# A change to a kernel

A Trainium2 kernel in raw Bass. Each change is traced through the code before it is run; then its result is given, and at the end why.

## The inputs

From the reference program:

~~~python
D_MODEL = 1024
BATCH = 1
SEQ = 128
DEPTH = 1
DEC_BATCH = 1
DEC_SEQ = 512
PAST_LEN = 128
GRID_W = 64
H_ATT = 8
HEAD_DIM = 64
D_ATT = H_ATT * HEAD_DIM
D_HYENA = 512
D_MIX = D_ATT + D_HYENA
D_IN = 3 * D_ATT + 3 * D_HYENA
NA_ROWS = 8
NA_COLS = 16
Q_BLOCK = 128
SHORT_CONV = 3
FILTER_BANDS = 16
EMB_DIM = 1 + 2 * FILTER_BANDS
FILTER_FF = 64
DECAY_TARGET = 1e-2
FAST_DECAY_PCT = 0.3
SLOW_DECAY_PCT = 1.5
MIN_DECAY = math.log(DECAY_TARGET) / SLOW_DECAY_PCT
MAX_DECAY = math.log(DECAY_TARGET) / FAST_DECAY_PCT
N_GROUPS = 4
EXPERTS_PER_GROUP = 4
N_EXPERTS = N_GROUPS * EXPERTS_PER_GROUP
TOP_K = 2
D_EXPERT = 512
N_MOD = 6
EPS = 1e-6
NEG_INF = -1e30
kernel_name = "hybrid_na_hyena_hmoe_diffusion_step"
f32 = jnp.float32
~~~

The reference program's inputs, by name, type and shape:

~~~text
x_prompt: float32 [1, 128, 1024]
x_sample: float32 [1, 512, 1024]
cache_k: float32 [1, 1, 128, 8, 64]
cache_v: float32 [1, 1, 128, 8, 64]
c: float32 [1, 1024]
c_ctx: float32 [1024]
w_ada: float32 [1, 1024, 6144]
b_ada: float32 [1, 6144]
norm1_g: float32 [1, 1024]
w_in: float32 [1, 1024, 3072]
rpb: float32 [1, 8, 15, 31]
conv_w: float32 [1, 3, 1536]
conv_b: float32 [1, 1536]
filt_w1: float32 [1, 33, 64]
filt_b1: float32 [1, 64]
filt_w2: float32 [1, 64, 64]
filt_b2: float32 [1, 64]
filt_w3: float32 [1, 64, 1024]
filt_freq: float32 [1, 64]
hyena_skip: float32 [1, 512]
gnorm_att: float32 [1, 512]
gnorm_hyena: float32 [1, 512]
w_out: float32 [1, 1024, 1024]
norm2_g: float32 [1, 1024]
router_grp_w: float32 [1, 1024, 4]
router_grp_b: float32 [1, 4]
router_exp_w: float32 [1, 1024, 16]
router_exp_b: float32 [1, 16]
w_gate: float32 [1, 16, 1024, 512]
w_up: float32 [1, 16, 1024, 512]
w_down: float32 [1, 16, 512, 1024]
final_g: float32 [1024]
~~~

## The kernel

This version passes the check below. Parts that the changes do not touch are left out, as marked.

~~~python
import math
from contextlib import ExitStack
import numpy as np
import concourse.bass as bass
from concourse import mybir
F32 = mybir.dt.float32
F16 = mybir.dt.float16
F32R = mybir.dt.float32r
I32 = mybir.dt.int32
U32 = mybir.dt.uint32
ALU = mybir.AluOpType
ACT = mybir.ActivationFunctionType
AX = mybir.AxisListType.X
P = 128
D = 1024
KT = D // P
LAT, CTX = 512, 128
TOK = LAT + CTX
NT = TOK // P
CT = NT - 1
H, DH = 8, 64
CH = 512
CB = CH // P
GRID_W, NA_ROWS, NA_COLS = 64, 8, 16
ROWS = LAT // GRID_W
FF, EMB = 64, 33
NG, EPG = 4, 4
NE = NG * EPG
FE = 512
# ... lines 30 to 36 left out
QW = 1024
# ... lines 38 to 63 left out
def fillers_out(v):
    if v == LATE_STEP:
        return []
# ... lines 67 to 72 stand in the diff
    def add(name, eng, bank=None):
        if bank is None:
            bank = turn[0] % 6
            turn[0] += 1
        jobs.append((name, bank, eng))
# ... lines 78 to 85 left out
        if layer == 0:
            add(("ckT",), "act")
# ... lines 88 to 105 stand in the diff
        for cb in range(CB):
            add(("hy", c, cb), "act")
# ... lines 108 to 123 stand in the diff
            add((c, cb), "act")
            if cb % 2:
# ... lines 126 to 169 left out
    add(("total",), "dve", 6)
    return jobs
# ... lines 172 to 183 stand in the diff
         (("ada", 2, 1), 3), (("ada", 2, 2), 2), (("ada", 2, 3), 3), (("wout", 0), 1), (("wout", 1), 2)]
CHUNKS = [c for c, _ in LOADS]
IN_SLOT = [s for _, s in LOADS]
NRING = 4
NCH = len(CHUNKS)
CHUNK = {c: i for i, c in enumerate(CHUNKS)}
ARRIVED = [16 * IN_SLOT[:i + 1].count(IN_SLOT[i]) for i in range(NCH)]
# ... lines 191 to 200 stand in the diff
    for c in CHUNKS:
        if c[0] == "ada":
            out.append(("ada", c[1]) if c[2] == ADA_PARTS - 1 else None)
        elif c[0] == "tables":
# ... lines 205 to 213 left out
def program(nc, a, outs):
    ctx = ExitStack()
    with ctx:
        def sb(name, shape, dt=F32):
            return ctx.enter_context(nc.sbuf_tensor(name, shape, dt))
        def sem(name):
            return ctx.enter_context(nc.semaphore(name))
# ... lines 221 to 239 left out
        slot = [part(f"slot{i}", kb, [P, 4 * QW], F32)[:, :] for i, kb in enumerate(slot_kb)]
# ... lines 241 to 243 left out
        big = sb("big", [P, 198 * KB])
        def at(kb, *shape):
            n = int(np.prod(shape))
            v = big[:, int(kb * KB):int(kb * KB) + n]
            if len(shape) == 1:
                return v
            names = "abcd"[:len(shape)]
            return v.rearrange(f"p ({' '.join(names)}) -> p {' '.join(names)}",
                               **{x: s for x, s in zip(names[1:], shape[1:])})
# ... lines 253 to 265 stand in the diff
        ustrip = at(104, CB, UW)
        z = at(114.25, CB, UW)
        x0 = at(124.5, CB, UW)
# ... lines 269 to 275 stand in the diff
        sq = at(167, CB, TOK)
        t1 = at(0, 2, TOK)
        QT, KTt = at(134.75, CB, TOK), at(124.5, CB, TOK)
        V = at(114.25, NT, CH)
        nkb = at(188, CH)
        base = at(147, H, NA_ROWS, 3 * NA_COLS)
# ... lines 282 to 314 left out
        mcol = sb("mcol", [P, 2, KT, 2])
# ... lines 316 to 327 left out
        iota = sb("iota", [P, P + 1], F16)
# ... lines 329 to 332 left out
        zeros = dftp[:, 0, :]
# ... lines 334 to 373 left out
        wp_high, wp_low = sem("w_in_high_ok"), sem("w_in_low_ok")
# ... lines 375 to 382 stand in the diff
        b_in = [sem(f"b_ada_in{i}") for i in range(ADA_GROUPS)]
# ... lines 384 to 390 left out
        sin_arg, sin_ok = sem("sin_arg"), sem("sin_ok")
# ... lines 392 to 398 stand in the diff
        kv_out = sem("kv_out")
# ... lines 400 to 439 left out
        strip_ok, fold_ok = sem("strip_ok"), sem("fold_ok")
        y_cp = sem("y_copied")
        f_rt, f_ok, f_out = sem("f_rt"), sem("f_ok"), sem("f_out")
        def full(eng, *name):
            eng.wait_ge(pe_full, JOB[name] + 1)
            return bank[JOBS[JOB[name]][1]]
        def have(eng, *name):
            eng.wait_ge(drained[JOBS[JOB[name]][2]], ORD[name])
        def drain(ins, *name):
            return ins.then_inc(drained[JOBS[JOB[name]][2]], 1)
# ... lines 450 to 452 left out
        def win_high(act, c, r):
            i = PROJ[c][1]
            act.wait_ge(chunk_in[IN_SLOT[i]], ARRIVED[i])
            act.copy(WP[c][r][:, :], slot[IN_SLOT[i]][:, r * QW:(r + 1) * QW]).then_inc(wp_high, 1)
        def win_low(dve, c, r):
            i = PROJ[c][1]
            dve.wait_ge(wp_high, 4 * c + r + 1)
            dve.tensor_tensor(WL[IN_SLOT[i]][:, r, :], slot[IN_SLOT[i]][:, r * QW:(r + 1) * QW],
                              WP[c][r][:, :].bitcast(F32), ALU.subtract).then_inc(wp_low, 1)
# ... lines 462 to 489 left out
        def turned_half(eng, copy, b, g):
# ... lines 491 to 493 left out
            drain(copy(turned_to(b)[:, 4 * g:4 * g + 4, :].rearrange("p a b -> p (a b)"), bk[:, :]), "xrT", b, g)
        def turned_x(act, b):
            for g in range(2):
# ... lines 497 to 508 stand in the diff
        @block.sync
        def _(sp):
            sp.dma_start(net, a["net"]).then_inc(in_mlp, 16)
            sp.dma_start(mw3.rearrange("p a n -> p (a n)"), a["w3"]).then_inc(in_w3, 16)
            def load_chunk(i):
# ... lines 514 to 520 left out
                src = chunk_src(CHUNKS[i])
                if len(src.shape) == 2:
# ... lines 523 to 533 stand in the diff
            for i in range(4, NCH - 1):
                load_chunk(i)
            full(sp, "V", NT - 1)
            sp.dma_start(x, a["x"].rearrange("(t p) n -> p t n", p=P)).then_inc(in_x, 16)
            load_chunk(NCH - 1)
            sp.wait_ge(zeros_ok, 1)
            sp.dma_start(y_dram.rearrange("(p a) (b n) -> p (a b) n", p=P, n=P),
                         zeros.unsqueeze(1).broadcast_to([P, 2 * TOK * D // P // P, P])).then_inc(table_zero, 16)
# ... lines 542 to 634 left out
        def _(pool):
            n_chain = [0]
            def link(ins):
                n_chain[0] += 1
                ins.then_inc(pool_chain, 1)
                pool.wait_ge(pool_chain, n_chain[0])
            pool.memset(scond[:, :, :], 0.0).then_inc(scond_ok, 1)
# ... lines 642 to 647 stand in the diff
                                    base=0, pattern=[[1, P]], channel_multiplier=-1))
            pool.memset(over[:, :], 0).then_inc(consts_ok, 1)
            pool.dma_start(rw[:, :, :], a["rw"].rearrange("(k p) n -> p k n", p=P)).then_inc(in_small, 16)
            pool.dma_start(rb[:, :], a["rb"].partition_broadcast(P)).then_inc(in_small, 16)
            pool.dma_start(iota[:, :], a["iota"]).then_inc(in_small, 16)
            pool.dma_start(tid[:, :], a["tid"]).then_inc(in_small, 16)
            pool.dma_start(maskb[:, :, :], a["maskb"]).then_inc(in_small, 16)
            have(pool, "invp")
            pool.memset(zeros, 0.0).then_inc(zeros_ok, 1)
            for r in range(ROWS):
                pool.dma_start(base[r * NA_COLS:(r + 1) * NA_COLS].rearrange("p h r c -> p h (r c)"),
                               a["rpb"][:, :, (NA_ROWS - 1 - r) * 3 * NA_COLS:(2 * NA_ROWS - 1 - r) * 3 * NA_COLS])\
                    .then_inc(in_base, 16)
            link(pool.memset(Tm, 0.0))
            pool.wait_ge(in_small, 5 * 16)
            pool.wait_ge(in_base, 16 * ROWS)
# ... lines 664 to 666 left out
            def bias(u):
# ... lines 668 to 680 left out
            def add_up(f):
                _, b, n = f
                if ADDED[f] == 1:
                    pool.wait_ge(in_x, 16)
                have(pool, *f)
                cols = slice(n * 512, (n + 1) * 512)
                pool.tensor_tensor(x[:, b, cols], x[:, b, cols], wtmp[:, (ADDED[f] - 1) % 2, :], ALU.add).then_inc(wt2_ok, 1)
# ... lines 688 to 759 left out
        def _(act):
            n_chain = [0]
            def link(ins):
                n_chain[0] += 1
                ins.then_inc(act_chain, 1)
                act.wait_ge(act_chain, n_chain[0])
            act.dma_start(cond[:, :, :], a["cond"]).then_inc(in_cond, 16)
            act.dma_start(craw, a["ck"]).then_inc(in_ctx, 16)
# ... lines 768 to 773 left out
            act.wait_ge(in_cond, 16)
            act.wait_ge(scond_ok, 1)
            act.activation(scond[:, :, 0:2], cond[:, :, :], ACT.Silu).then_inc(cond_ok, 1)
            for layer in range(2):
                n = (FF, P)[layer]
                for i, (lo, hi) in enumerate(((0, LAT), (LAT, TOK))):
                    act.wait_ge(sin_arg, 2 * layer + i + 1)
                    act.activation(mh[layer][0:n, lo:hi], mtmp[0][0:n, lo:hi], ACT.Sin, scale=TURN).then_inc(sin_ok, 1)
# ... lines 782 to 787 stand in the diff
                                    accum_out=ss[:, 0, t:t + 1]))
            act.wait_ge(consts_ok, 2)
            act.activation(ss[:, 1, :], ss[:, 0, :], ACT.Sqrt, bias=epsb[:, :]).then_inc(x_rt, 1)
# ... lines 791 to 802 stand in the diff
            for k in range(1, KT, 2):
# ... lines 804 to 809 stand in the diff
                ins = act.activation(hT[:, k, LAT:TOK], b[:, j * P:(j + 1) * P], ACT.Identity, scale=mcol[:, 0, k, 1:2],
                                     bias=mcol[:, 1, k, 1:2])
            drain(ins, "xTp", 1)
            for k in range(KT):
                have(act, "xT", k)
                act.copy(hTh[:, k, 0:LAT], hT[:, k, 0:LAT]).then_inc(hTh_ok, 1)
                if k in (1, 3):
                    win_high(act, 0, 2 + k // 2)
# ... lines 818 to 823 stand in the diff
            def conv_input(c, cb):
                b = full(act, "hy", c, cb)
# ... lines 826 to 829 left out
                dst = ustrip[:, cb, 1:1 + LAT].rearrange("p (r b c) -> p b r c", r=ROWS, c=NA_COLS)
                drain(act.copy(dst[:, 0:CT - 1], b[:, 0:FRONT].rearrange("p (b r c) -> p b r c", r=ROWS, c=NA_COLS)), "hy", c, cb)
# ... lines 832 to 835 left out
            def conv_rest(c, pair):
                two = slice(2 * pair, 2 * pair + 2)
                b = full(act, "hyp", c, pair)[:, :].rearrange("p (a n) -> p a n", a=2)
                dst = ustrip[:, two, 1:1 + LAT].rearrange("p a (r b c) -> p b a r c", r=ROWS, c=NA_COLS)
                act.copy(dst[:, CT - 1], b[:, :, 0:P].rearrange("p a (r c) -> p a r c", c=NA_COLS))
                drain(act.copy(ustrip[:, two, LAT + 2:LAT + 2 + CTX], b[:, :, P:P + CTX]), "hyp", c, pair)
                have(act, "hyp", c, pair)
                for d in range(2 * pair, 2 * pair + 2):
                    dst = (z[:, d], ctmp[:, d % 2], x0[:, d])[c][:, 0:UW - 3]
                    if c == 1 and d >= 2:
# ... lines 846 to 853 stand in the diff
                for pair in range(2):
# ... lines 855 to 857 left out
            for t in range(NT):
                b = full(act, "zT", t)
# ... lines 860 to 876 stand in the diff
                    act.activation(sq[:, cb, :], hyoT[:, cb, :], ACT.Square).then_inc(hsq_ok, 1)
# ... lines 878 to 883 stand in the diff
                    drain(act.activation(dst[:, cb, 0:FRONT], b[:, 0:FRONT], ACT.Copy, scale=scale), ch, cb)
                    if ch == "k":
                        win_high(act, 5, cb)
# ... lines 887 to 889 left out
                    drain(act.activation(dst[:, cb - 1:cb + 1, FRONT:TOK], b[:, :].rearrange("p (a n) -> p a n", a=2), ACT.Copy,
                                         scale=scale), ch + "p", cb // 2)
                if ch == "q":
# ... lines 893 to 901 left out
                    act.dma_start(cv, a["cv"]).then_inc(in_ctx, 16)
            for t in range(NT):
                b = full(act, "V", t)
                drain(act.copy(V[:, t, :], b[:, :]), "V", t)
            b = full(act, "nk")
            drain(act.copy(nkb, b[:, :]), "nk")
            have(act, "nk")
            act.dma_start(outs["v"], V[:, CT, :]).then_inc(kv_out, 16)
# ... lines 910 to 920 left out
            def probs_turned(u):
# ... lines 922 to 925 left out
                drain(act.copy(PT[:, u % 2, 0:nk, :].rearrange("p a b -> p (a b)"), b[:, 0:nk * P]), "pt", u)
# ... lines 927 to 933 left out
            def last_x1_square(half, dst, done):
                act.wait_ge(x1_ok, half + 1)
                act.activation(sq_out[:, half * 512:(half + 1) * 512], x[:, NT - 1, half * 512:(half + 1) * 512], ACT.Square,
                               scale=1.0 / 32.0, accum_out=dst).then_inc(done, 1)
# ... lines 938 to 1056 left out
            with act.If(v > 0):
                act.wait_ge(yL_ok, 2 * KEPT)
                act.wait_ge(f_sum, 2 * NT)
                for s in range(KEPT):
                    act.copy(yout[:, s, :], x[:, 0, :]).then_inc(y_cp, 1)
# ... lines 1062 to 1065 left out
        def _(dve):
            n_chain = [0]
            def link(ins):
                n_chain[0] += 1
                ins.then_inc(dve_chain, 1)
                dve.wait_ge(dve_chain, n_chain[0])
            dve.memset(epsb[:, :], EPS).then_inc(consts_ok, 1)
            dve.wait_ge(in_mlp, 16)
            def ada(g):
# ... lines 1075 to 1079 left out
                drain(dve.tensor_tensor(m, b[:, :], b_buf[g], ALU.add), "ada", g)
# ... lines 1081 to 1087 left out
            for layer in range(2):
                n = (FF, P)[layer]
                for i, (lo, hi) in enumerate(((0, LAT), (LAT, TOK))):
# ... lines 1091 to 1094 left out
                    drain(dve.tensor_scalar(v, b[0:n, 0:hi - lo], mlp_c[0:n, layer:layer + 1], turns[0:n, :],
# ... lines 1096 to 1099 left out
                    if layer:
                        link(last)
                        last = dve.memset(mtmp[0][FF:P, lo:lo + 1], 0.0)
                    last.then_inc(sin_arg, 1)
# ... lines 1104 to 1123 stand in the diff
            mc = b[:, :].rearrange("p (q v h r) -> p v h q r", q=4, v=2, r=QUAD)
            for v, dst in ((0, mcol[:, 1]), (1, mraw)):
                ins = dve.tensor_copy(dst.rearrange("p (h q) c -> p h q c", q=4), mc[:, v, :, :, 0:2])
            drain(ins, "mcol")
            have(dve, "mcol")
            dve.scalar_tensor_tensor(out=mcol[:, 0], in0=mraw, scalar=1.0,
# ... lines 1130 to 1136 stand in the diff
                dve.tensor_tensor(hTl[part], hT[part], hTh[part].bitcast(F32), ALU.subtract).then_inc(hTl_ok, 1)
            for k in range(0, KT, 2):
                b = full(dve, "xT", k)
                drain(dve.tensor_scalar(hT[:, k, 0:LAT], b[:, :], mcol[:, 0, k, 0:1], mcol[:, 1, k, 0:1],
# ... lines 1141 to 1147 left out
            drain(ins, "xTp", 0)
            for r in range(4):
                if r:
                    win_low(dve, 0, r)
# ... lines 1152 to 1160 stand in the diff
                    win_low(dve, c + 1, r)
                for cb in range(CB):
                    n += 1
                    dst = (z[:, cb], ctmp[:, cb % 2], x0[:, cb])[c][:, 0:UW - 3]
                    w = cwb[:, HYROW[c], cb, :]
                    dve.wait_ge(tap_ok, n)
# ... lines 1167 to 1171 left out
                    if c == 1:
                        dve.tensor_tensor(z[:, cb, 0:UW - 3], z[:, cb, 0:UW - 3], dst, ALU.mult).then_inc(z_ok, 1)
# ... lines 1174 to 1180 left out
            drain(dve.tensor_tensor(Kp[:, 1, :], re[:, :], Kp[:, 1, :], ALU.mult), "ufp", 0)
            drain(dve.tensor_tensor(Kp[:, 0, :], im[:, :], Kp[:, 0, :], ALU.mult), "ufp", 1)
# ... lines 1183 to 1191 stand in the diff
                link(dve.tensor_tensor(ytmp[:, 1], si, ki, ALU.mult))
                dve.tensor_tensor(ki, sr, ki, ALU.mult)
                link(dve.tensor_tensor(kr, si, kr, ALU.mult))
                dve.tensor_tensor(sr, ytmp[:, 0], ytmp[:, 1], ALU.subtract)
                link(dve.tensor_tensor(si, ki, kr, ALU.add))
                dve.tensor_tensor(K[:, kt, 0], SD[:, kt, 0], SD[:, kt, 1], ALU.add)
                dve.tensor_tensor(K[:, kt, 1], SD[:, kt, 0], SD[:, kt, 1], ALU.subtract).then_inc(y_ok, 1)
                dve.wait_ge(y_ok, kt + 2)
# ... lines 1200 to 1203 left out
            for cb in range(CB):
                b = full(dve, "inv", cb)
                by_parity = "p (m a) -> p m a"
                drain(dve.scalar_tensor_tensor(out=t1[:, cb % 2, 0:LAT].rearrange(by_parity, a=2),
# ... lines 1208 to 1220 left out
            drain(ins, "invp")
            have(dve, "invp")
            for cb in range(CB):
                dve.tensor_tensor(hyoT[:, cb, LAT:TOK], t1[:, cb % 2, cb // 2 * P:cb // 2 * P + P],
                                  x0[:, cb, LAT + 1:LAT + 1 + CTX], ALU.mult).then_inc(hyo_ok, 1)
# ... lines 1226 to 1231 left out
            drain(dve.tensor_copy(ss[:, 5, :], b[:, 0:NT]), "hst")
# ... lines 1233 to 1271 left out
                drain(dve.tensor_copy(ss[:, 3, b:b + 1], bk[:, b:b + 1]), "ast", b)
# ... lines 1273 to 1279 left out
            def shifted_half(b, g):
                cols = slice(g * 512, (g + 1) * 512)
# ... lines 1282 to 1314 left out
            def weighted(f):
# ... lines 1316 to 1321 left out
                cols = slice(n * 512, (n + 1) * 512)
# ... lines 1323 to 1603 left out
        def _(pe):
            def open_bank(*name):
                j = JOB[name]
                prev = [q for q in range(j) if JOBS[q][1] == JOBS[j][1]]
                if prev:
                    have(pe, *JOBS[prev[-1]][0])
                return bank[JOBS[j][1]]
            def close(ins):
                ins.then_inc(pe_full, 1)
            def group(out, terms, start=True):
                for i, (l, r) in enumerate(terms):
                    ins = pe.matmul(out, l, r, start=(i == 0), stop=(i == len(terms) - 1))
                return ins
            def chunk(c):
                i = CHUNK[c]
                pe.wait_ge(chunk_in[IN_SLOT[i]], ARRIVED[i])
                return slot[IN_SLOT[i]]
            def turn(out, src):
                return pe.transpose(out, src, ident[:, :])
            pe.wait_ge(consts_ok, 2)
            def ada(g, part):
# ... lines 1625 to 1635 left out
            pe.wait_ge(in_mlp, 16)
            for layer in range(2):
# ... lines 1638 to 1644 left out
                if layer == 0:
                    pe.wait_ge(in_ctx, 16)
# ... lines 1647 to 1653 left out
            for t in range(NT):
                if t in (0, CT):
                    pe.wait_ge(sin_ok, 3 + t // CT)
                for d in range(2):
                    b = open_bank("filt", t, d)
                    close(pe.matmul(b[:, :], mh[1][:, t * P:(t + 1) * P], mw3[:, d, :], start=True, stop=True))
                if t == 1:
                    ada(0, 1)
            def context(jobp, tile_p):
# ... lines 1663 to 1698 stand in the diff
                for i, (u, v) in enumerate(((0, 0), (0, 1), (1, 0))):
# ... lines 1700 to 1707 left out
            def win_parts(c, k, lo, hi):
                cols = slice(k % 2 * 512 + lo, k % 2 * 512 + hi)
# ... lines 1710 to 1724 left out
            def project_first():
                banks = [open_bank("hy", 0, cb) for cb in range(CB)]
                for k in range(KT):
# ... lines 1728 to 1730 left out
                    for cb in range(CB):
                        ins = products(banks[cb][:, 0:FRONT], win_parts(0, k, cb * P, (cb + 1) * P), input_parts(k, 0, FRONT),
# ... lines 1733 to 1738 stand in the diff
                    bp = open_bank("hyp", 0, cb // 2)
                    ins = split_group(bp[:, cb % 2 * rest:(cb % 2 + 1) * rest],
                                      [(win_parts(0, k, cb * P, (cb + 1) * P), input_parts(k, FRONT, TOK)) for k in range(KT)])
# ... lines 1742 to 1745 left out
            for c in range(1, 3):
                project(("hy", c), ("hyp", c), c)
                if c == 1:
                    ada(1, 1)
                    ada(1, 2)
# ... lines 1751 to 1766 stand in the diff
            for cb in range(CB):
# ... lines 1768 to 1774 stand in the diff
            for cb in range(CB):
                ins = group(b[:, cb * P:(cb + 1) * P], [(Kp[:, ri, cb * P:(cb + 1) * P], dftp[:, 2 + ri, :])
                                                        for ri in range(2)])
# ... lines 1778 to 1798 left out
            pe.wait_ge(in_ctx, 32)
# ... lines 1800 to 1821 left out
            def values(v):
# ... lines 1823 to 1827 left out
                for j in range(1 + len(kts)):
                    for u in heads(v):
                        h = u % H
                        cols = slice(h * DH, (h + 1) * DH)
# ... lines 1832 to 1938 left out
            def step(p, i, s, m=None):
# ... lines 1940 to 1942 left out
                for w, freed in ((0, sil_ok), (1, hid_ok)):
# ... lines 1944 to 1946 left out
                    for r in range(4):
                        pe.wait_ge(low_ok[w], n * 4 + (r + 1))
                        for k in range(2):
                            cols = slice(k * FE, (k + 1) * FE)
# ... lines 1951 to 1962 left out
                if m != 0:
# ... lines 1964 to 1967 left out
                    for f in range(FE // P):
# ... lines 1969 to 1971 left out
                        for half in range(2):
                            cols = slice(half * 512, (half + 1) * 512)
# ... lines 1974 to 2020 left out
            with pe.If(v > 0):
                pe.wait_ge(f_mul, 2 * NT)
                with pe.Fori(1, NT + 1) as p:
                    one_pass(p)
# ... lines 2025 to 2042 stand in the diff
        th = 2 * np.pi * ((2 * k + 1) * n % (4 * L)) / (4 * L)
# ... lines 2044 to 2055 stand in the diff
    for kind, b in enumerate((0, 1, LAT // P - 1)):
        for p in range(P):
            qc = b * NA_COLS + p % NA_COLS
            cs = min(max(qc - NA_COLS // 2, 0), GRID_W - NA_COLS)
# ... lines 2060 to 2066 stand in the diff
        "tid": (np.arange(NT)[None, :] * P + np.arange(P)[:, None] - BASE).astype(np.float16),
    }
def kernel(**inp):
# ... lines 2070 to 2072 left out
    def cols(v):
# ... lines 2074 to 2079 left out
    latent = g["x_sample"][0].reshape(ROWS, CT, NA_COLS, D).transpose(1, 0, 2, 3).reshape(LAT, D)
    taps = np.stack([*g["conv_w"][0], g["conv_b"][0]], 0)
# ... lines 2082 to 2088 stand in the diff
    net[:, TOK + 3 * FF:TOK + 3 * FF + 3] = np.tile(np.stack([g["filt_b1"][0], g["filt_b2"][0], g["filt_freq"][0]], 1), (2, 1))
    arrays = {
        "x": np.concatenate([latent, g["x_prompt"][0]], 0),
# ... lines 2092 to 2098 left out
        "net": net, "w3": np.tile(np.concatenate([g["filt_w3"][0][:, :CH], g["filt_w3"][0][:, CH:]], 0), (1, 2)),
# ... lines 2100 to 2118 left out
~~~

## The check

Each version is built for the chip and then run in the instruction-level simulator with its race detector on. The run must end, and the outputs must be finite and agree with the reference within bounds. A version can fail by a data race, a semaphore race, a deadlock, NaN or inf, wrong values, a read of memory that it has not written, or a refusal by the build. The simulator fills memory that was never written with NaN and refuses most reads of bytes that still belong to an earlier tile. The race detector takes semaphore waits and drains, with what follows from them, as order. Queue order serves between TensorE's matmuls and transposes, except in the row-tile case below; on another engine it does not order a compute instruction's write after an earlier compute instruction's read, whatever the distance. It also counts as data races, when nothing orders them, two engines on one PSUM bank and 32-partition quadrant, reads included; two matmuls from different row tiles of one tiling mode into one bank and quadrant; and two Pool instructions in which different Q7 cores both read or both write the same 16 partitions, the cores being counted from each operand's start partition. A wait on an engine's compute instruction covers its earlier compute instructions. Most reads of SBUF or PSUM bytes last written under another tensor's name are refused, padding included.

## Change 1, to the kernel above

~~~diff
--- before.py
+++ after.py
@@ -67,6 +67,7 @@
     return (FILL[v - 1] if v == LATE_STEP + 1 else []) + FILL.get(v, [])
 def stat_of(v):
     return v // PAIRS - 1 if v > PAIRS and v % PAIRS == 2 and v // PAIRS <= NT else None
+PHASES = (2, 0, 3, 1)
 def psum_jobs():
     jobs = []
     turn = [0, 0]
@@ -88,18 +89,18 @@
     for t in range(NT):
         for d in range(2):
             add(("filt", t, d), "dve")
-    for kt in range(2):
-        for par in (1, 0):
-            for ri in range(2):
-                add(("kf", kt, ri, par), "act" if par else "dve")
-            if (kt, par) == (0, 0):
-                add(("ada", 0), "dve", 7)
-            if (kt, par) == (1, 1):
-                add(("mcol",), "dve", 6)
-    for k in range(KT):
+    for par in (1, 0):
+        add(("kf", 0, 0, par), "act" if par else "dve")
+    add(("ada", 0), "dve", 7)
+    for k in range(2):
+        add(("xT", k), "act" if k % 2 else "dve")
+    add(("mcol",), "dve", 6)
+    for k in range(2, KT):
         add(("xT", k), "act" if k % 2 else "dve")
     for g in range(2):
         add(("xTp", g), "act" if g else "dve")
+    for par in (1, 0):
+        add(("kf", 0, 1, par), "act" if par else "dve", 7 - par)
     for ri in range(2):
         add(("kfp", ri), "act")
     for c in range(3):
@@ -108,16 +109,18 @@
             if cb % 2 and c > 0:
                 add(("hyp", c, cb // 2), "act")
         if c == 0:
+            for ri in range(2):
+                for par in (1, 0):
+                    add(("kf", 1, ri, par), "act" if par else "dve", 7 - par)
             for pair in range(2):
                 add(("hyp", c, pair), "act")
     for t in range(NT):
         add(("zT", t), "act")
     for ri in range(2):
         add(("ufp", ri), "dve")
-    for kt in range(2):
-        for par in (1, 0):
-            for ri in range(2):
-                add(("uf", kt, ri, par), "act" if par else "dve")
+    for ri in range(2):
+        for r in PHASES:
+            add(("uf", ri, r), "act" if r >= 2 else "dve")
     add(("ada", 1), "dve", 7)
     for c in "qk":
         for cb in range(CB):
@@ -172,12 +175,13 @@
 JOBS = psum_jobs()
 JOB = {name: i for i, (name, _, _) in enumerate(JOBS)}
 ORD = {}
-LATER = {("ast", NT - 1): ("wa", NT - 1, 0)}
+LATER = {("ast", NT - 1): ("wa", NT - 1, 0), ("mcol",): ("xT", 0), ("kf", 1, 0, 1): ("hy", 0, 0),
+         **{("hy", 0, cb): ("hy", 0, cb + 1) for cb in range(CB - 1)}}
 for _name, _bank, _eng in JOBS:
     if _name not in LATER.values():
-        for _n in (_name, LATER.get(_name)):
-            if _n is not None:
-                ORD[_n] = 1 + sum(1 for n in ORD if JOBS[JOB[n]][2] == _eng)
+        while _name is not None:
+            ORD[_name] = 1 + sum(1 for n in ORD if JOBS[JOB[n]][2] == _eng)
+            _name = LATER.get(_name)
 LOADS = [(("ada", 0, 0), 0), (("ada", 0, 1), 1), (("ada", 0, 2), 2), (("ada", 0, 3), 3), (("win", WVH), 0),
          (("win", WX1), 1), (("win", WX0), 2), (("ada", 1, 0), 3), (("ada", 1, 1), 3), (("ada", 1, 2), 0),
          (("win", WQ), 1), (("tables",), 3), (("ada", 1, 3), 2), (("win", WK), 2), (("ada", 2, 0), 1), (("win", WV), 1),
@@ -191,10 +195,12 @@
 ESLOTS = 6
 ESLOT = [1, 2, 0, 3, 4, 5]
 PROJ = [(w, CHUNK[("win", w)]) for w in HY + [WQ, WK, WV]]
-WIN_KB = [[167, 171, 140, 125], [182, 186, 190, 194], [167, 171, 140, 178],
+WIN_KB = [[167, 171, 133.5, 125], [182, 186, 190, 194], [167, 171, 140, 178],
           [188, 192, 167, 171], [178, 182, 188, 192], [0, 4, 8, 12]]
 HYROW = range(3)
 HALF = LAT // 2
+FORWARD = 2 * 4 * P
+TABLES = FORWARD + 2 * 2 * 2 * HALF
 FRONT = 3 * P
 def last_jobs():
     out = []
@@ -253,13 +259,13 @@
         x = at(64, NT, D)
         s_flt, d_flt = at(104, NT, CH), at(114, NT, CH)
         dec = at(124, NT, CH)
-        net = at(134, TOK + 3 * FF + 4)
+        net = at(134, TOK + 3 * FF + 4 + 2 * NT)
+        decay = net[:, TOK + 3 * FF + 4:TOK + 3 * FF + 4 + 2 * NT].rearrange("p (a t) -> p a t", t=NT)
         zf = net[:, 0:TOK]
         mw3 = at(137.5, 2, CH)
         mh = [at(141.5, TOK), at(144, TOK)]
         K, Kp = at(147, 2, 2, 2, CH), at(163, 2, CH)
-        fwd = at(84, 2, 2, 2, HALF)
-        kodd = at(92, 2, 2, CH)
+        kodd = [at(129.5, 2, CH), at(178, 2, CH)]
         mtmp = [at(167, TOK), at(169.5, TOK)]
         xn = at(178, NT, D)
         UW = 644
@@ -269,7 +275,7 @@
         ctmp = at(134.75, 2, UW)
         zt = at(178, NT, CH)
         SD = at(0, 2, 2, 2, CH)
-        uodd = at(135, 2, 2, CH)
+        uodd = [at(135, 2, CH), at(139, 2, CH)]
         ytmp = at(178, 2, 2, CH)
         yptmp = [at(175, CH), at(145, CH)]
         hyoT = at(104, CB, TOK)
@@ -375,8 +381,8 @@
         pe_full = sem("pe_bank_full")
         drained = {"act": sem("act_bank_drained"), "dve": sem("dve_bank_drained")}
         chunk_in = [sem(f"chunk_in{i}") for i in range(NRING)]
-        in_mlp, in_w3, in_dec, in_cond, in_small, in_x, in_base, in_ctx = (
-            sem(n) for n in ("in_mlp", "in_w3", "in_dec", "in_cond", "in_small", "in_x", "in_base", "in_ctx"))
+        in_mlp, in_w3, iota_ok, dec_ok, in_cond, in_small, in_x, in_base, in_ctx = (
+            sem(n) for n in ("in_mlp", "in_w3", "channel_numbers_ok", "decay_ok", "in_cond", "in_small", "in_x", "in_base", "in_ctx"))
         in_dft, in_fwd, in_cols = sem("in_dft"), sem("in_forward_table"), sem("in_cols")
         x_in = [sem(f"x_tile_in{t}") for t in range(NT)]
         mcol_ok = sem("mcol_ok")
@@ -392,7 +398,7 @@
         filt_ok = sem("filt_ok")
         x_rt, x_rs, xn_ok = sem("x_rt"), sem("x_rs"), sem("xn_ok")
         conv_ok, z_ok = sem("conv_ok"), sem("z_ok")
-        tap_ok = sem("conv_tap_ok")
+        tap_ok, sets_ok = sem("conv_tap_ok"), sem("frequency_sets_ok")
         y_ok = sem("y_ok")
         hyo_ok, hsq_ok, hg_ok = sem("hyo_ok"), sem("hsq_ok"), sem("hyena_gained")
         hrt = sem("h_root")
@@ -497,12 +503,14 @@
                 turned_half(act, act.copy, b, g)
         def chunk_src(c):
             if c[0] == "tables":
-                return a["dft"]
+                return a["dft"][:, 0:TABLES]
             if c[0] == "ada":
                 return a["w_ada"][c[2] * 2 * P:(c[2] + 1) * 2 * P, c[1] * AW:(c[1] + 1) * AW].rearrange("(k p) n -> p k n", p=P)
             w = {"win": a["w_in"], "wout": a["w_out"]}[c[0]]
             return w[:, c[1] * 512:(c[1] + 1) * 512].rearrange("(k p) n -> p k n", p=P)
         def chunk_view(i):
+            if CHUNKS[i][0] == "tables":
+                return slot[IN_SLOT[i]][:, 0:TABLES].rearrange("p (k n) -> p k n", n=512)
             return slot[IN_SLOT[i]].rearrange("p (k n) -> p k n", n=AW if CHUNKS[i][0] == "ada" else 512)
         pairs = NE // 2
         block = ctx.enter_context(nc.Block())
@@ -523,11 +531,12 @@
                     src = src.rearrange("p (k n) -> p k n", n=512)
                 sp.dma_start(chunk_view(i), src).then_inc(chunk_in[IN_SLOT[i]], 16)
             load_chunk(0)
-            sp.dma_start(dec, a["dec"].rearrange("(t p) n -> p t n", p=P)).then_inc(in_dec, 16)
             load_chunk(1)
             for t in range(NT):
                 sp.dma_start(x[:, t, :], a["x"][t * P:(t + 1) * P, :]).then_inc(x_in[t], 16)
-            sp.dma_start(fwd.rearrange("p a b c d -> p (a b c d)"), a["dft"][:, 0:8 * HALF]).then_inc(in_fwd, 16)
+            for kt in range(2):
+                sp.dma_start(K[:, kt, 0].rearrange("p b n -> p (b n)"),
+                             a["dft"][:, TABLES + kt * 2 * CH:TABLES + (kt + 1) * 2 * CH]).then_inc(in_fwd, 16)
             load_chunk(2)
             load_chunk(3)
             sp.dma_start(dftp[:, :, :], a["dftp"]).then_inc(in_dft, 16)
@@ -642,6 +651,8 @@
             link(pool.memset(ident[:, :], 0.0))
             link(pool.affine_select(out=ident[:, :], in_=ident[:, :], compare_op=ALU.not_equal, fill=1.0,
                                     base=0, pattern=[[-1, P]], channel_multiplier=1))
+            pool.iota(dec[:, NT - 1, :], pattern=[[1, CH]], base=0, channel_multiplier=0,
+                      allow_small_or_imprecise_dtypes=True).then_inc(iota_ok, 1)
             link(pool.memset(ones[:, :], 1.0))
             link(pool.memset(ones16[:, :], 1.0))
             link(pool.affine_select(out=tri[:, :], in_=ones16[:, :], compare_op=ALU.is_gt, fill=0.0,
@@ -782,6 +793,11 @@
                 if layer == 0:
                     b = full(act, "ckT")
                     drain(act.copy(ckT[:, :, :].rearrange("p a b -> p (a b)"), b[:, :]), "ckT")
+            act.wait_ge(iota_ok, 1)
+            act.wait_ge(in_mlp, 16)
+            for t in range(NT):
+                act.activation(dec[:, t, :], dec[:, NT - 1, :], ACT.Exp, scale=decay[:, 0, t:t + 1],
+                               bias=decay[:, 1, t:t + 1]).then_inc(dec_ok, 1)
             for t in range(NT):
                 act.wait_ge(x_in[t], 16)
                 link(act.activation(xn[:, t, :], x[:, t, :], ACT.Square, scale=1.0 / 32.0,
@@ -791,12 +807,10 @@
             act.wait_ge(x_rs, 1)
             for t in range(NT):
                 act.activation(xn[:, t, :], x[:, t, :], ACT.Copy, scale=ss[:, 2, t:t + 1]).then_inc(xn_ok, 1)
-            for kt in range(2):
-                for ri in range(2):
-                    b = full(act, "kf", kt, ri, 1)
-                    drain(act.copy(kodd[:, kt, ri, :], b[:, :]), "kf", kt, ri, 1)
-            for r in range(2):
-                win_high(act, 0, r)
+            def odd_half(kt, ri):
+                b = full(act, "kf", kt, ri, 1)
+                drain(act.copy(kodd[kt][:, ri, :], b[:, :]), "kf", kt, ri, 1)
+            odd_half(0, 0)
             act.wait_ge(in_cols, 48)
             act.wait_ge(xn_ok, NT)
             act.wait_ge(mcol_ok, 1)
@@ -804,6 +818,8 @@
                 b = full(act, "xT", k)
                 drain(act.activation(hT[:, k, 0:LAT], b[:, :], ACT.Identity, scale=mcol[:, 0, k, 0:1],
                                      bias=mcol[:, 1, k, 0:1]), "xT", k)
+                if k in (3, 5):
+                    win_high(act, 0, k // 2 - 1)
             b = full(act, "xTp", 1)
             for j in range(4):
                 k = 4 + j
@@ -818,6 +834,7 @@
             for g in range(2):
                 have(act, "xTp", g)
             act.copy(hTh[:, :, LAT:TOK], hT[:, :, LAT:TOK]).then_inc(hTh_ok, 1)
+            odd_half(0, 1)
             for ri in range(2):
                 b = full(act, "kfp", ri)
                 drain(act.copy(Kp[:, ri, :], b[:, :]), "kfp", ri)
@@ -846,8 +863,10 @@
                         act.wait_ge(z_ok, d - 1)
                     act.activation(dst, ustrip[:, d, 1:UW - 2], ACT.Identity, scale=cwb[:, HYROW[c], d, 1:2],
                                    bias=cwb[:, HYROW[c], d, 3:4]).then_inc(tap_ok, 1)
+            odd_half(1, 0)
             for cb in range(CB):
                 conv_input(0, cb)
+            odd_half(1, 1)
             for pair in range(2):
                 conv_rest(0, pair)
             for c in range(1, 3):
@@ -860,17 +879,17 @@
                 drain(act.copy(zt[:, t, :], b[:, :]), "zT", t)
             for r in range(2, 4):
                 win_high(act, 3, r)
-            for kt in range(2):
-                for ri in range(2):
-                    b = full(act, "uf", kt, ri, 1)
-                    drain(act.copy(uodd[:, kt, ri, :], b[:, :]), "uf", kt, ri, 1)
+            for ri in range(2):
+                for r in (2, 3):
+                    b = full(act, "uf", ri, r)
+                    drain(act.copy(uodd[ri][:, r - 2, :], b[:, :]), "uf", ri, r)
             def store_rows(g):
                 for q in range(4):
                     n = (4 * g + q) * 512
                     act.dma_start(m_dram[:, n:n + 512], mrow[g][q * QUAD:q * QUAD + 2, :]).then_inc(m_out[g - 1], 16)
-            full(act, "uf", 1, 1, 0)
+            full(act, "uf", 1, 1)
             load_bias(1)
-            have(act, "uf", 1, 1, 0)
+            have(act, "uf", 1, 1)
             def hyena_gain():
                 act.wait_ge(hyo_ok, CB)
                 for cb in range(CB):
@@ -878,6 +897,7 @@
                 act.wait_ge(hsq_ok, CB)
                 for cb in range(CB):
                     act.activation(hyoT[:, cb, :], hyoT[:, cb, :], ACT.Copy, scale=chn[:, 1, cb:cb + 1]).then_inc(hg_ok, 1)
+            act.wait_ge(sets_ok, 1)
             for ch, dst, scale in (("q", QT, -DH ** -0.5), ("k", KTt, 1.0)):
                 for cb in range(CB):
                     b = full(act, ch, cb)
@@ -1104,20 +1124,39 @@
                 if layer == 0:
                     dve.wait_ge(in_w3, 16)
                     dve.tensor_scalar(mw3[FF:P, 1, :], mw3[FF:P, 0, :], -1.0, None, ALU.mult).then_inc(w3n_ok, 1)
-            dve.wait_ge(in_dec, 16)
             for t in range(NT):
+                dve.wait_ge(dec_ok, NT if t == NT - 1 else t + 1)
                 for d, dst in enumerate((s_flt, d_flt)):
                     b = full(dve, "filt", t, d)
                     drain(dve.tensor_tensor(dst[:, t, :], b[:, :], dec[:, t, :], ALU.mult), "filt", t, d)
             dve.wait_ge(x_rt, 1)
             dve.reciprocal(ss[:, 2, :], ss[:, 1, :]).then_inc(x_rs, 1)
-            def fold(job, kt, odd, dst):
+            def fold(kt, ri):
+                b = full(dve, "kf", kt, ri, 0)
+                have(dve, "kf", kt, ri, 1)
+                odd = kodd[kt][:, ri, :]
+                dve.tensor_tensor(K[:, kt, 0, ri, :], b[:, :], odd, ALU.add)
+                drain(dve.tensor_tensor(K[:, kt, 1, ri, :], b[:, :], odd, ALU.subtract), "kf", kt, ri, 0)
+            def phase_pair(ri, r):
+                b = full(dve, "uf", ri, r)
+                have(dve, "uf", ri, r + 2)
+                two = uodd[ri][:, r, :]
+                dve.tensor_tensor(SD[:, r, 0, ri, :], b[:, :], two, ALU.add)
+                ins = dve.tensor_tensor(SD[:, 1, 1, ri, :] if r == 0 else two, b[:, :], two, ALU.subtract)
+                drain(ins, "uf", ri, r)
+            def frequency_sets():
                 for ri in range(2):
-                    b = full(dve, job, kt, ri, 0)
-                    have(dve, job, kt, ri, 1)
-                    dve.tensor_tensor(dst[:, 0, ri, :], b[:, :], odd[:, kt, ri, :], ALU.add)
-                    drain(dve.tensor_tensor(dst[:, 1, ri, :], b[:, :], odd[:, kt, ri, :], ALU.subtract), job, kt, ri, 0)
-            fold("kf", 0, kodd, K[:, 0])
+                    have(dve, "uf", ri, 1)
+                a, c, e = SD[:, 0, 0], SD[:, 1, 0], SD[:, 1, 1]
+                link(dve.tensor_tensor(SD[:, 0, 1], a, c, ALU.subtract))
+                link(dve.tensor_tensor(a, a, c, ALU.add))
+                d_re, d_im = uodd[0][:, 1, :], uodd[1][:, 1, :]
+                dve.tensor_tensor(c[:, 0], e[:, 0], d_im, ALU.subtract)
+                link(dve.tensor_tensor(c[:, 1], e[:, 1], d_re, ALU.add))
+                dve.tensor_tensor(e[:, 0], e[:, 0], d_im, ALU.add)
+                dve.tensor_tensor(e[:, 1], e[:, 1], d_re, ALU.subtract).then_inc(sets_ok, 1)
+                dve.wait_ge(sets_ok, 1)
+            fold(0, 0)
             ada(0)
             dve.wait_ge(in_cols, 48)
             b = full(dve, "mcol")
@@ -1130,7 +1169,6 @@
                                      in1=g1c[:, :].unsqueeze(2).broadcast_to([P, KT, 2]),
                                      op0=ALU.add, op1=ALU.mult).then_inc(mcol_ok, 1)
             dve.wait_ge(mcol_ok, 1)
-            fold("kf", 1, kodd, K[:, 1])
             def input_low(k):
                 dve.wait_ge(hTh_ok, k + 1)
                 part = (slice(None), k, slice(0, LAT)) if k < KT else (slice(None), slice(None), slice(LAT, TOK))
@@ -1152,9 +1190,13 @@
                 input_low(2 * r)
                 input_low(2 * r + 1)
             input_low(KT)
+            fold(0, 1)
             full(dve, "kfp", 1)
+            fold(1, 0)
             for lo, hi in ((0, 1), (LAT + 1, LAT + 2), (UW - 2, UW)):
                 dve.memset(ustrip[:, :, lo:hi], 0.0).then_inc(strip_ok, 1)
+            fold(1, 1)
+            have(dve, "kf", 1, 1, 0)
             n = 0
             for c in range(3):
                 for r in range(4 if c < 2 else 2):
@@ -1183,9 +1225,10 @@
             have(dve, "ufp", 1)
             link(dve.tensor_tensor(Kp[:, 1, :], Kp[:, 1, :], Kp[:, 0, :], ALU.add))
             dve.tensor_tensor(Kp[:, 0, :], p0, p1, ALU.subtract).then_inc(y_ok, 1)
-            for kt in range(2):
-                fold("uf", kt, uodd, SD[:, kt])
-            have(dve, "uf", 1, 1, 0)
+            for ri in range(2):
+                for r in range(2):
+                    phase_pair(ri, r)
+            frequency_sets()
             for kt in range(2):
                 sr, si, kr, ki = SD[:, kt, :, 0], SD[:, kt, :, 1], K[:, kt, :, 0], K[:, kt, :, 1]
                 dve.tensor_tensor(ytmp[:, 0], sr, kr, ALU.mult)
@@ -1663,36 +1706,42 @@
                 for ri in range(2):
                     b = open_bank(jobp, ri)
                     close(pe.matmul(b[:, :], dftp[:, ri, :], tile_p[ri], start=True, stop=True))
-            def spectrum(job, kt, F, tiles, parities=(1, 0)):
-                for par in parities:
-                    for ri in range(2):
-                        b = open_bank(job, kt, ri, par)
-                        close(group(b[:, :], [(F[:, par, ri, t, kt * P:(kt + 1) * P], tiles[ri][:, 2 * par + t, :])
-                                              for t in range(2)]))
+            def filter_spectrum(kt, ri):
+                F = K[:, kt, 0, ri, :].rearrange("p (a t k) -> p a t k", a=2, k=P)
+                for par in (1, 0):
+                    b = open_bank("kf", kt, ri, par)
+                    close(group(b[:, :], [(F[:, par, t, :], (s_flt, d_flt)[ri][:, 2 * t + par, :]) for t in range(2)]))
+            def spectrum(ri, F):
+                for r in PHASES:
+                    b = open_bank("uf", ri, r)
+                    close(pe.matmul(b[:, :], F[:, r, :], zt[:, r, :], start=True, stop=True))
+            def turn_input(k):
+                b = open_bank("xT", k)
+                for t in range(CT):
+                    ins = turn(b[:, t * P:(t + 1) * P], xn[:, t, k * P:(k + 1) * P])
+                close(ins)
             have(pe, "filt", NT - 1, 1)
-            pe.wait_ge(in_fwd, 16)
-            spectrum("kf", 0, fwd, (s_flt, d_flt))
+            pe.wait_ge(in_fwd, 32)
+            filter_spectrum(0, 0)
             ada(0, 2)
             ada(0, 3)
-            spectrum("kf", 1, fwd, (s_flt, d_flt), (1,))
+            pe.wait_ge(xn_ok, NT)
+            for k in range(2):
+                turn_input(k)
             have(pe, "ada", 0)
             b = open_bank("mcol")
             for q in range(4):
                 ins = turn(b[:, q * P:(q + 1) * P], mrow[0][:, q * P:(q + 1) * P])
             close(ins)
-            spectrum("kf", 1, fwd, (s_flt, d_flt), (0,))
-            pe.wait_ge(xn_ok, NT)
-            for k in range(KT):
-                b = open_bank("xT", k)
-                for t in range(CT):
-                    ins = turn(b[:, t * P:(t + 1) * P], xn[:, t, k * P:(k + 1) * P])
-                close(ins)
+            for k in range(2, KT):
+                turn_input(k)
             for g in range(2):
                 b = open_bank("xTp", g)
                 for j in range(4):
                     k = 4 * g + j
                     ins = turn(b[:, j * P:(j + 1) * P], xn[:, CT, k * P:(k + 1) * P])
                 close(ins)
+            filter_spectrum(0, 1)
             pe.wait_ge(in_dft, 16)
             context("kfp", (s_flt[:, CT, :], d_flt[:, CT, :]))
             def products(out, l, r, first, last):
@@ -1733,6 +1782,8 @@
                                        k == 0, k == KT - 1)
                         if k == KT - 1:
                             close(ins)
+                for ri in range(2):
+                    filter_spectrum(1, ri)
                 pe.wait_ge(hTl_ok, KT + 1)
                 rest = TOK - FRONT
                 for cb in range(CB):
@@ -1751,16 +1802,17 @@
             pe.wait_ge(z_ok, CB)
             for t in range(NT):
                 b = open_bank("zT", t)
-                lo = 2 * P * (t % 2) + t // 2
-                cols = slice(lo, lo + 2 * P - 1, 2) if t < CT else slice(LAT + 1, LAT + 1 + CTX)
+                cols = slice(t, LAT, CT) if t < CT else slice(LAT + 1, LAT + 1 + CTX)
                 for cb in range(CB):
                     ins = turn(b[:, cb * P:(cb + 1) * P], z[:, cb, cols])
                 close(ins)
             have(pe, "zT", NT - 1)
-            F = chunk(("tables",)).rearrange("p (d a b t k) -> p d a b t k", d=2, a=2, b=2, k=HALF)
+            tables = chunk(("tables",))
+            forward = tables[:, 0:FORWARD].rearrange("p (b r k) -> p b r k", b=2, k=P)
+            inverse = tables[:, FORWARD:TABLES].rearrange("p (a b t k) -> p a b t k", a=2, b=2, k=HALF)
             context("ufp", (zt[:, CT, :], zt[:, CT, :]))
-            for kt in range(2):
-                spectrum("uf", kt, F[:, 0], (zt, zt))
+            for ri in range(2):
+                spectrum(ri, forward[:, ri])
             ada(1, 3)
             project(("q",), ("qp",), 3)
             pe.wait_ge(y_ok, 3)
@@ -1768,7 +1820,7 @@
                 b = open_bank("inv", cb)
                 for par in range(2):
                     ins = group(b[:, par * HALF:(par + 1) * HALF],
-                                [(K[:, kt, par, ri, cb * P:(cb + 1) * P], F[:, 1, par, ri, kt, :])
+                                [(K[:, kt, par, ri, cb * P:(cb + 1) * P], inverse[:, par, ri, kt, :])
                                  for ri in range(2) for kt in range(2)])
                 close(ins)
             b = open_bank("invp")
@@ -2025,18 +2077,17 @@
                 sums(1)
 def constants():
     f = np.float32
-    feats, decs = [], []
-    lo, hi = math.log(1e-2) / 1.5, math.log(1e-2) / 0.3
-    deltas = np.abs(np.linspace(lo, hi, CH))
+    feats, times = [], []
+    lo, hi = abs(math.log(1e-2) / 1.5), abs(math.log(1e-2) / 0.3)
     fb = np.linspace(1e-4, 15, 16)[:, None]
     for L in (LAT, CTX):
         t = np.linspace(0.0, 1.0, L)[None, :]
         w = 2.0 * np.pi * np.arange(L)[None, :] / L
         if L == LAT:
-            order = np.r_[0:L:2, 1:L:2]
+            order = np.concatenate([np.arange(r, L, 4) for r in range(4)])
             t, w = t[:, order], w[:, order]
         feats.append(np.concatenate([t, np.cos(fb * w), -np.sin(fb * w)], axis=0))
-        decs.append(np.exp(-t.T * deltas[None, :]))
+        times.append(t[0])
     def transforms(L):
         n, k = np.arange(L)[:, None], np.arange(L)[None, :]
         th = np.pi * ((2 * k + 1) * n % (4 * L)) / (2 * L) * 1.0
@@ -2044,12 +2095,16 @@
         return np.cos(th), -np.sin(th)
     def parities(m):
         return np.stack([m[0::2], m[1::2]], 0)
-    forward, inverse = [], []
-    for m in transforms(LAT):
-        m = m[:, :LAT // 2]
-        forward.append(parities(m).reshape(2, 2, P, LAT // 2).transpose(2, 0, 1, 3))
+    forward, inverse, filters = [], [], []
+    for m, mirrored in zip(transforms(LAT), (1.0, -1.0)):
+        forward.append(m[:, :P].reshape(P, 4, P))
+        m = np.concatenate([m[:, :P], mirrored * m[:, 2 * P - 1:P - 1:-1]], 1)
         inverse.append(parities(m / LAT).reshape(2, LAT // 2, 2, P).transpose(3, 0, 2, 1))
-    dft = np.concatenate([np.stack(forward, 2).reshape(P, -1), np.stack(inverse, 2).reshape(P, -1)], 1)
+        filters.append(m.reshape(P, 2, 2, 2, P).transpose(0, 3, 2, 1, 4))
+    dft = np.concatenate([np.stack(forward, 1).reshape(P, -1), np.stack(inverse, 2).reshape(P, -1),
+                          np.stack(filters, 2).reshape(P, -1)], 1)
+    t = np.concatenate(times).reshape(NT, P).T
+    decay = np.concatenate([-t * (hi - lo) / (CH - 1), -t * lo], 1)
     c, s = transforms(CTX)
     dftp = np.stack([c, s, c.T / CTX, s.T / CTX], 1)
     maskb = np.full((P, 3, 3 * NA_COLS), 1e30)
@@ -2060,7 +2115,7 @@
             kc = (b - 1) * NA_COLS + np.arange(3 * NA_COLS)
             maskb[p, kind, (kc >= cs) & (kc < cs + NA_COLS)] = 0.0
     return {
-        "zf": np.concatenate(feats, 1).astype(f), "dec": np.concatenate(decs, 0).astype(f),
+        "zf": np.concatenate(feats, 1).astype(f), "decay": decay.astype(f),
         "dft": dft.astype(f), "dftp": dftp.astype(f), "maskb": maskb.astype(f),
         "iota": np.tile(np.arange(P + 1, dtype=np.float16), (P, 1)),
         "toks": np.tile(np.arange(TOK, dtype=np.float16), (P, 1)),
@@ -2082,7 +2137,8 @@
     padded = np.pad(g["rpb"][0], ((0, 0), (0, 0), (NA_COLS, NA_COLS)))
     shifted = np.stack([padded[:, :, NA_COLS - 1 - c:4 * NA_COLS - 1 - c] for c in range(NA_COLS)], 0)
     made = constants()
-    net = np.zeros((P, TOK + 3 * FF + 4), np.float32)
+    net = np.zeros((P, TOK + 3 * FF + 4 + 2 * NT), np.float32)
+    net[:, TOK + 3 * FF + 4:] = made.pop("decay")
     net[0:EMB, 0:TOK] = made.pop("zf")
     net[0:EMB, TOK:TOK + FF] = g["filt_w1"][0]
     net[0:FF, TOK + FF:TOK + 3 * FF] = np.tile(g["filt_w2"][0], (1, 2))
~~~

### Trace

1. The diff, in order.
- Jobs: the `kf` jobs are split so that kt=1 comes after `hy 0`, on banks 6/7. `uf` becomes (ri, r) over `PHASES`.
- `LATER`/`ORD` become chains.
- `WIN_KB[0][2]` moves from 140 to 133.5. `FORWARD`=1024 and `TABLES`=3072 are new.
- `net` grows by 10 floats for `decay`. `fwd` goes away, and the filter tables load into `K[:, kt, 0]`. `kodd` sits at 129.5 and 178, `uodd` at 135 and 139.
- Semaphores: `in_dec` goes; `iota_ok`, `dec_ok` and `sets_ok` arrive.
- SP: the `dec` load is dropped, and two table DMAs count on `in_fwd`.
- Pool: an iota into `dec[:, 4]`. Act: five Exp instructions into `dec`. Act and DVE: `odd_half`, `fold`, `phase_pair`, `frequency_sets`.
- PE: `filter_spectrum`, `spectrum`, `turn_input`. Host: new constants.

2. Order of drains. Act issues `kf 1 0 1`, then `hy 0 0..3`, then `kf 1 1 1`. The loop over `JOBS` reaches `kf 1 0 1` after `hy 0 *`, which are skipped because they are values of `LATER`. The `while` then numbers `kf 1 0 1`, `hy 0 0`, 1, 2, 3, and after them `kf 1 1 1`. The two orders agree. DVE issues `kf 0 0 0`, `ada 0`, `mcol`, `xT 0`, `xT 2`, ..., `xTp 0`, `kf 0 1 0`, `kf 1 0 0`, `kf 1 1 0`. The chain `mcol` → `xT 0` gives the same. Closed.

3. PE closes against job order. PE closes `kf 0 0 1`, `kf 0 0 0`, `ada 0`, `xT 0`, `xT 1`, `mcol`, `xT 2..7`, `xTp`, `kf 0 1 *`, `kfp`, `hy 0 *`, `kf 1 *`, `hyp 0`. The job list has the same order, so `full` counts hold.

4. Deadlock on banks 6 and 7? `kf 1 0 1` (bank 6) needs `kf 0 1 1` drained, by Act before `kfp`. `kf 1 0 0` (bank 7) needs `kf 0 1 0`, drained by DVE after `input_low(KT)`. `kf 1 1 0` (bank 7) needs `kf 1 0 0`, drained inside `fold(1, 0)`, which needs the two already closed `kf 1 0` jobs and Act's drain of `kf 1 0 1`. No cycle appears.

5. Space. `net` is 640+192+4+10 = 846 floats = 3.305 KB, so it ends at 137.305, below `mw3` at 137.5. `kodd[0]` covers 129.5–133.5 inside `dec` (124–134). Its writer waits `full(act, "kf", 0, 0, 1)`, and PE opened that after `have(pe, "filt", NT - 1, 1)`, so the DVE reads of `dec` are over. `kodd[1]` covers 178–182 on `xn`; PE's transposes precede `kf 1 0 1`. `WP[0][2]` at 133.5–137.5 clears `kodd[0]`. Closed.

6. Generation of `dec`. Pool writes `dec[:, NT - 1, :]` and increments `iota_ok`; Act waits it and `in_mlp`, so the iota and `decay` are present. The loop is `act.activation(dec[:, t, :], dec[:, NT - 1, :], ACT.Exp, ...).then_inc(dec_ok, 1)`. Trip t=0 reads `dec[:, 4]` (132–134 KB) and writes `dec[:, 0]` (124–126). Trip t=2 reads `dec[:, 4]` and writes 128–130. Trip t=3 reads `dec[:, 4]` and writes 130–132. Trip t=4 reads and writes `dec[:, 4]`.

7. Is the t=4 write ordered after the reads of trips 0..3? Act has no wait in this loop: no `link`, and no `act.wait_ge(dec_ok, 4)`. Only DVE waits `dec_ok`. The check takes semaphore waits and drains as order, and says that queue order outside TensorE does not order a write after an earlier read, at any distance. So the write of `dec[:, 4, :]` is unordered with four reads of the same 2 KB in each partition. The surrounding code does link such pairs: `link(dve.tensor_tensor(ytmp[:, 1], si, ki, ALU.mult))` stands before `ki` is overwritten. The suspicion stands as a data race on every schedule.

8. `phase_pair`, r=1. `two = uodd[ri][:, 1, :]`. The first instruction reads `two` into `SD[:, 1, 0, ri, :]`; the second writes `two` from `b - two`. Nothing waits between them. This is the same fault on DVE. For r=0 the second destination is `SD[:, 1, 1, ri, :]`, which is clean.

9. `frequency_sets`. `have(dve, "uf", ri, 1)` covers all inputs. `link` stands before `a` is overwritten, again before `c`, and `link` on `c[:, 1]` comes before `e` is overwritten. Closed.

10. `ustrip` memsets against the late spectra. `ustrip` starts at 104 KB and has 4*644 = 2576 floats; `s_flt` has 2560, so the last 16 floats lie on `d_flt[:, 0, 0:16]`. The memset of `(UW - 2, UW)` at cb=3 writes floats 2574 and 2575, which are `d_flt[:, 0, 14:16]`. It stands after `fold(1, 0)` and before `fold(1, 1)`. PE's `filter_spectrum(1, 1)` with par=0, t=0 reads `d_flt[:, 0, :]`, and its bank 7 opens only after `fold(1, 0)` has drained. Both follow the same event and neither waits for the other: a cross-engine race, on real data.

11. `conv_input(0, cb)` on Act writes `ustrip` over `s_flt` after `odd_half(1, 0)`, which waits only for `kf 1 0 1`; `kf 1 0 0` still reads `s_flt[:, 0]` and `s_flt[:, 2]`. Lines 826–829 are left out and may hold a wait on `strip_ok`, so this one stays open.

12. Other operands. `K[:, kt, 0]` holds 1024 floats, matched by 2*CH columns from `TABLES + kt*1024`, and `in_fwd` is waited at 32. `fold(0, 0)` overwrites `K[:, 0, 0, 0]` only after PE closed both readers. The phase columns `slice(t, LAT, CT)` give 128 columns and match the host's stride-4 order. The Exp reproduces -t*(lo + ch*(hi-lo)/511), the old slopes.

13. Weighing. No deadlock, build limit or wrong table shows in the printed lines. The first fault met is the in-place t=4 Exp on Act, certain on every schedule under the check's ordering rule. The `ustrip` memset over `d_flt` and the in-place `two` write follow later. The forecast is a data race.

Verdict before the run: it fails with a data race (chance of passing: 4 in 100).

### Result

The version failed with a data race.

~~~text
RaceCondition: Single-core race (core 0)
READ(big) without proper synchronization with prior op WRITE(big) which is DVE instruction #62, but this READ is only synchronized with DVE instructions through #59.
Prior Instruction I-2780 : DVE Memset out=[dt.float32@big_set+27266:[[50688, 128], [644, 4], [1, 2]]] mode=Const constant=0  update:S[strip_ok]++1
Current Instruction I-5311 :  PE Matmult wait:S[dve_bank_drained]>=24 out=[dt.float32@bank7_set:[[512, 128], [1, 512]]] in=[dt.float32@big_set+29184:[[50688, 128], [1, 512]], dt.float32@big_set+40192:[[50688, 128], [1, 128]]] start_tensor_calc=True stop_tensor_calc=False tile_size=(128, 128) tile_position=(0, 0) 
~~~

## Trying a fix

Step 10 found this: Memset at 27266 clears floats 14 and 15 of `d_flt[:, 0, :]` (29184), read by PE's bank 7 matmul. `strip_ok` must follow `kf 1 1 0` full; a wait after `fold(1, 1)` could deadlock. Also mended: steps 7, 8 and 11.

~~~diff
--- before.py
+++ after.py
@@ -797,4 +797,6 @@
             act.wait_ge(in_mlp, 16)
             for t in range(NT):
+                if t == NT - 1:
+                    act.wait_ge(dec_ok, NT - 1)
                 act.activation(dec[:, t, :], dec[:, NT - 1, :], ACT.Exp, scale=decay[:, 0, t:t + 1],
                                bias=decay[:, 1, t:t + 1]).then_inc(dec_ok, 1)
@@ -865,4 +867,5 @@
                                    bias=cwb[:, HYROW[c], d, 3:4]).then_inc(tap_ok, 1)
             odd_half(1, 0)
+            full(act, "kf", 1, 0, 0)
             for cb in range(CB):
                 conv_input(0, cb)
@@ -1142,5 +1145,5 @@
                 have(dve, "uf", ri, r + 2)
                 two = uodd[ri][:, r, :]
-                dve.tensor_tensor(SD[:, r, 0, ri, :], b[:, :], two, ALU.add)
+                link(dve.tensor_tensor(SD[:, r, 0, ri, :], b[:, :], two, ALU.add))
                 ins = dve.tensor_tensor(SD[:, 1, 1, ri, :] if r == 0 else two, b[:, :], two, ALU.subtract)
                 drain(ins, "uf", ri, r)
@@ -1194,4 +1197,5 @@
             full(dve, "kfp", 1)
             fold(1, 0)
+            full(dve, "kf", 1, 1, 0)
             for lo, hi in ((0, 1), (LAT + 1, LAT + 2), (UW - 2, UW)):
                 dve.memset(ustrip[:, :, lo:hi], 0.0).then_inc(strip_ok, 1)
~~~

The memsets now follow PE's last read of `d_flt[:, 0, :]`. PE can close `kf 1 1 0` once `kf 1 0 1` and `kf 1 0 0` are drained, both before the new wait can block anything, and it needs no `hy 0` drain, so no cycle appears. The extra Act and DVE waits count only earlier instructions. The remaining risk is a second overlap behind left-out lines, such as `WP[2][3]` at 178 over `kodd[1]`. Chance of passing: 77 in 100.

The patched version passed the check.

The pass confirms that PE's last read of `d_flt` now precedes the memsets; the patched version was not run on a chip. The new DVE `full` cures the race; the other three hunks are untested alone. DVE gives up overlap; only the `(UW - 2, UW)` memset needed that wait. "The extra Act and DVE waits count only earlier instructions" is false: both `full` waits count PE's closes. The deadlock remark guessed at left-out lines.

## Why change 1 failed

The deciding rule is the message's: a read must be synchronized with the other engine's write. Before the change every `kf` job closed before `kfp`, and `full(dve, "kfp", 1)` preceded the memsets, so the overlap did no harm. The Trainium skill's architecture page calls unsynced concurrent access to one memory a real hazard. A chip could therefore feed zeros into two filter channels (not run).

The trace in hindsight. The outcome was reached with the wrong cause ranked first; step 10 holds the reported pair exactly.

Step 7, "a data race on every schedule", is false: the failing run went past the Exp loop, whose results the filter spectra need, and reported a later pair. Step 13, "The first fault met is the in-place t=4 Exp", is false: it is the memset against PE's read. Why the check accepts that loop despite the stated queue rule is not printed; the writer itself also reads the bytes, which is a likely reason only.

Step 8, "the same fault on DVE", is not borne out: the failing run stopped before `phase_pair`, and the patched version had a `link` there. That pair has the same in-place form as the accepted Exp.

Step 11 rested on left-out lines. The patched version adds a wait on `kf 1 0 0` there, so its pass does not show whether the left-out lines already held one.

To carry over. When a change delays the last reads of a buffer past the first writes of another that overlaps it, compute both end addresses, padding columns included, and find what orders each late read with each early write, such as a semaphore wait or a drain.
